# A change to a kernel

A Trainium2 kernel in Tile. Each change is traced through the code before it is run; then its result is given, and at the end why.

## The inputs

From the reference program:

~~~python
D_MODEL = 2048
BATCH = 1
SEQ = 128
DEPTH = 1
DEC_BATCH = 1
DEC_SEQ = 512
PAST_LEN = 128
GRID_W = 64
H_A = 16
HEAD_A = 64
W_A = H_A * HEAD_A
H_B = 16
W_B = 1024
BLK_B = W_B // H_B
CONV_W = 4
CONV_PAD_L = 2
CONV_PAD_R = CONV_W - 1 - CONV_PAD_L
LORA_DEC = 96
LORA_ICLR = 96
LORA_VRES = 64
LRU_C = 8.0
RMS_EPS = 1e-6
GN_EPS = 64e-5
N_IN = 4 * W_A + 2 * W_B + 2 * D_MODEL
SPLITS = (W_A, 2 * W_A, 3 * W_A, 4 * W_A, 4 * W_A + W_B, 4 * W_A + 2 * W_B, 4 * W_A + 2 * W_B + D_MODEL)
kernel_name = 'bidir_rwkv7_rglru_prefix_diffusion_step'
_drawn_inputs = setup_inputs
def setup_inputs(seed: int = 0) -> dict:
    key = jax.random.key(seed)
    ks = iter(jax.random.split(key, 48))
    L, D = DEPTH, D_MODEL
    def nrm(shape, s):
        return jax.random.normal(next(ks), shape, jnp.float32) * s
    def uni(shape, lo, hi):
        return jax.random.uniform(next(ks), shape, jnp.float32, lo, hi)
    inp = {}
    inp['x_prompt'] = nrm((BATCH, SEQ, D), 1.0)
    inp['x_sample'] = nrm((DEC_BATCH, DEC_SEQ, D), 1.0)
    inp['c'] = nrm((DEC_BATCH, D), 1.0)
    inp['state_rwkv'] = nrm((DEC_BATCH, L, 2, H_A, HEAD_A, HEAD_A), 0.5)
    inp['state_lru'] = nrm((DEC_BATCH, L, 2, W_B), 0.5)
    inp['c_ctx'] = nrm((D,), 1.0)
    inp['norm_g'] = 1.0 + nrm((L, D), 0.1)
    inp['ada_w'] = nrm((L, D, 3 * D), 0.5 * D ** -0.5)
    inp['ada_b'] = nrm((L, 3 * D), 0.02)
    inp['w_in'] = nrm((L, D, N_IN), D ** -0.5)
    inp['mu_rkv'] = uni((L, 3, W_A), 0.0, 1.0)
    inp['dec_w0'] = uni((L, 2, W_A), -3.0, 1.0)
    inp['dec_w1'] = nrm((L, 2, D, LORA_DEC), D ** -0.5)
    inp['dec_w2'] = nrm((L, 2, LORA_DEC, W_A), 0.5 * LORA_DEC ** -0.5)
    inp['iclr_w0'] = nrm((L, 2, W_A), 0.5)
    inp['iclr_w1'] = nrm((L, 2, D, LORA_ICLR), D ** -0.5)
    inp['iclr_w2'] = nrm((L, 2, LORA_ICLR, W_A), 0.5 * LORA_ICLR ** -0.5)
    inp['vres_w0'] = nrm((L - 1, W_A), 0.5)
    inp['vres_w1'] = nrm((L - 1, D, LORA_VRES), D ** -0.5)
    inp['vres_w2'] = nrm((L - 1, LORA_VRES, W_A), 0.5 * LORA_VRES ** -0.5)
    inp['k_k'] = 0.85 + nrm((L, W_A), 0.05)
    inp['k_a'] = 1.0 + nrm((L, W_A), 0.05)
    inp['r_k'] = nrm((L, H_A, HEAD_A), 0.1)
    inp['lnx_g'] = 1.0 + nrm((L, W_A), 0.1)
    inp['lnx_b'] = nrm((L, W_A), 0.02)
    inp['w_out_a'] = nrm((L, W_A, D), W_A ** -0.5)
    inp['conv_w'] = nrm((L, CONV_W, W_B), CONV_W ** -0.5)
    inp['conv_b'] = nrm((L, W_B), 0.02)
    inp['gr_w'] = nrm((L, 2, H_B, BLK_B, BLK_B), BLK_B ** -0.5)
    inp['gr_b'] = nrm((L, 2, W_B), 0.02)
    inp['gi_w'] = nrm((L, 2, H_B, BLK_B, BLK_B), BLK_B ** -0.5)
    inp['gi_b'] = nrm((L, 2, W_B), 0.02)
    a_root = uni((L, 2, W_B), 0.9, 0.999) ** (1.0 / LRU_C)
    inp['lru_lambda'] = jnp.log(a_root) - jnp.log1p(-a_root)
    inp['w_out_b'] = nrm((L, W_B, D), W_B ** -0.5)
    inp['w_out'] = nrm((L, D, D), D ** -0.5)
    inp['final_g'] = 1.0 + nrm((D,), 0.1)
    return inp
def setup_inputs(seed=0):
    import zlib
    import numpy as np
    out = dict(_drawn_inputs(seed))
    spreads = {}
    factors = {'state_rwkv': 6.058,
     'lnx_g': 5.235,
     'lnx_b': 29.386,
     'gr_b': 8.0,
     'gi_b': 7.472,
     'state_lru': 2.947}
    for name, (base, spread) in spreads.items():
        noise = np.random.default_rng([zlib.crc32(name.encode()), seed]).standard_normal(out[name].shape)
        drawn = base * np.exp(spread * noise) if base else spread * noise
        out[name] = __import__('jax').numpy.asarray(drawn.astype(out[name].dtype))
    for name, factor in factors.items():
        out[name] = (out[name] * factor).astype(out[name].dtype)
    return out
~~~

## The kernel

This version passes the check below. Parts that the changes do not touch are left out, as marked.

~~~python
from contextlib import ExitStack
import math
import numpy as np
import concourse.bass as bass
import concourse.tile as tile
from concourse import mybir
from concourse._compat import with_exitstack
F32 = mybir.dt.float32
F32R = mybir.dt.float32r
AF = mybir.ActivationFunctionType
ALU = mybir.AluOpType
PSUM = bass.MemoryType.PSUM
DRAM = bass.MemoryType.DRAM
P = 128
D = 2048
KT = D // P
WA = 1024
NT = WA // P
TS = 512
TP = 128
T = TS + TP
HT = T // 2
CH = 64
NC = T // CH
LR = 96
PACE = 0.55
SLOT = 660
RMS_EPS = 1e-6
GN_EPS = 64e-5
DECAY = math.exp(-0.5)
PAR = ["mu0", "mu1", "mu2", "k_k", "k_a", "r_k", "lnx_g", "lnx_b", "cw0", "cw1", "cw2", "cw3", "conv_b",
       "dw0", "dw1", "iw0", "iw1", "grb0", "grb1", "gib0", "gib1", "lam0", "lam1", "h00", "h01"]
NPAR = len(PAR)
C_ID, C_ONE, C_BLK, C_MSK, C_SEL, C_SCAN = 0, 128, 256, 384, 640, 642
C_END = C_SCAN + T
HB = CH // 2
NB = 4 * NC
def _consts():
    c = np.zeros((P, C_END), np.float32)
    p = np.arange(P)
    j = (p % CH)[:, None]
    t = np.arange(CH)[None, :]
    c[:, C_ID:C_ID + P] = np.eye(P)
    c[:, C_ONE:C_ONE + P] = 1.0
    c[:, C_BLK:C_BLK + P] = (p[:, None] // CH == p[None, :] // CH)
    c[:, C_MSK:C_MSK + 256] = np.concatenate([j < t, j <= t, j > t, j >= t], 1)
    c[:, C_SEL:C_SEL + 2] = p[:, None] % 32 == np.arange(2)[None, :]
    c[:, C_SCAN:C_SCAN + T] = np.arange(T)[None, :] % CH != 0
    return c
def _lay_out(inp):
    f = {k: np.asarray(v) for k, v in inp.items()}
    a = {}
    x = np.concatenate([f["x_sample"][0], f["x_prompt"][0]], 0)
    a["xt"] = x.T.reshape(KT, P, T).transpose(1, 0, 2)
    def wtiles(w, m):
        k, n = w.shape
        return w.reshape(k // (8 * P), 8, P, n // m, m).transpose(3, 0, 2, 1, 4).reshape(n // m, k // (8 * P), P, 8 * m)
    a["w_in"] = wtiles(f["w_in"][0], P)
    a["w_a"] = wtiles(f["w_out_a"][0], P)
    a["w_b"] = wtiles(f["w_out_b"][0], P)
    a["w_o"] = wtiles(f["w_out"][0], P)
    lw1 = np.concatenate([f["dec_w1"][0, 0], f["dec_w1"][0, 1], f["iclr_w1"][0, 0], f["iclr_w1"][0, 1]], 1)
    lw1 = lw1.reshape(4, 4, P, 3, P).transpose(0, 3, 2, 1, 4).reshape(6, 2, P, 4 * P)
    a["lw1"] = lw1.transpose(0, 2, 1, 3).reshape(6, P, 8 * P)
    a["lw2"] = np.stack([f["dec_w2"][0, 0], f["dec_w2"][0, 1], f["iclr_w2"][0, 0], f["iclr_w2"][0, 1]], 1)
    w = f["ada_w"][0].reshape(4, 4, P, 3, 4, 512)
    a["ada_w"] = w.transpose(3, 4, 0, 2, 1, 5).reshape(3, 4, 4, P, 4 * 512)
    a["ada_b"] = f["ada_b"][0].reshape(3, KT, P).transpose(2, 0, 1)
    a["cond"] = np.stack([f["c"][0], f["c_ctx"]], 1).reshape(KT, P, 2).transpose(1, 0, 2)
    a["gains"] = np.stack([f["norm_g"][0], f["final_g"]], 0).reshape(2, KT, P).transpose(2, 0, 1)
    par = [f["mu_rkv"][0, 0], f["mu_rkv"][0, 1], f["mu_rkv"][0, 2], f["k_k"][0], f["k_a"][0], f["r_k"][0].reshape(-1),
           f["lnx_g"][0], f["lnx_b"][0], *f["conv_w"][0], f["conv_b"][0], *f["dec_w0"][0], *f["iclr_w0"][0],
           *f["gr_b"][0], *f["gi_b"][0], *f["lru_lambda"][0], *f["state_lru"][0, 0]]
    a["par"] = np.stack(par, 0).reshape(NPAR, NT, P).transpose(2, 0, 1)
    g = np.zeros((4, NT, P, P), np.float32)
    for n, w in enumerate((f["gr_w"][0, 0], f["gr_w"][0, 1], f["gi_w"][0, 0], f["gi_w"][0, 1])):
        w = w.reshape(NT, 2, CH, CH)
        g[n, :, :CH, :CH] = w[:, 0]
        g[n, :, CH:, CH:] = w[:, 1]
    a["gw"] = g.transpose(1, 2, 0, 3)
    s = f["state_rwkv"][0, 0].reshape(2, NT, 2, CH, CH)
    a["s0"] = s.transpose(1, 2, 4, 0, 3).reshape(NT, P, 2, CH)
    a["cst"] = _consts()
    return {k: np.ascontiguousarray(v) for k, v in a.items()}
OUTS = {"y_out": (KT, P, T), "s_out": (NT, P, 2, CH), "h_out": (P, 2, NT)}
@with_exitstack
def step_kernel(ctx: ExitStack, tc: tile.TileContext, xt, w_in, w_a, w_b, w_o, lw1, lw2, ada_w, ada_b, cond, gains,
                par, gw, s0, cst, y_out, s_out, h_out):
    nc = tc.nc
    V, S, G, PE = nc.vector, nc.scalar, nc.gpsimd, nc.tensor
    ctx.enter_context(tc.manual_schedule())
    keep = ctx.enter_context(tc.tile_pool(name="keep", bufs=1))
    wpool = ctx.enter_context(tc.tile_pool(name="wpool", bufs=3))
    dram = ctx.enter_context(tc.tile_pool(name="dram", bufs=1, space=DRAM))
    pp = ctx.enter_context(tc.tile_pool(name="pp", bufs=2, space=PSUM))
    pr = ctx.enter_context(tc.tile_pool(name="pr", bufs=4, space=PSUM))
    def ps2():
        return pp.tile([P, 2, 512], F32, tag="pj", name="pj")
    def ps1():
        return pr.tile([P, 512], F32, tag="rw", name="rw")
    c = keep.tile([P, C_END], F32, name="c")
    nc.sync.dma_start(c, cst)
    ident, ones, blk = c[:, C_ID:C_ID + P], c[:, C_ONE:C_ONE + P], c[:, C_BLK:C_BLK + P]
    sel = c[:, C_SEL:C_SEL + 2]
    smask = c[:, C_SCAN:C_SCAN + T]
    pt = keep.tile([P, NPAR, NT], F32, name="pt")
    gn = keep.tile([P, 2, KT], F32, name="gn")
    adb = keep.tile([P, 3, KT], F32, name="adb")
    mod = keep.tile([P, 3, KT, 2], F32, name="mod")
    hfin = keep.tile([P, 2, NT], F32, name="hfin")
    epsr = keep.tile([P, 2], F32, name="epsr")
    dv = keep.tile([P, 19, NT], F32, name="dv")
    sp4 = keep.tile([P, 2, NT], F32, name="sp4")
    sp4n = keep.tile([P, 2, NT], F32, name="sp4n")
    def pc(name, i):
        k = PAR.index(name)
        return pt[:, k, i:i + 1]
    def dc(k, i):
        return dv[:, k, i:i + 1]
    def derive(pool):
        V.tensor_scalar(dv[:, 0:3], pt[:, 0:3], -1.0, 1.0, ALU.mult, ALU.add)
        V.tensor_scalar(dv[:, 3:6], pt[:, 0:3], 0.25, None, ALU.mult)
        V.tensor_scalar(dv[:, 6:9], pt[:, 0:3], 0.5, None, ALU.mult)
        kb = PAR.index("dw0")
        V.tensor_scalar(dv[:, 9:17], pt[:, kb:kb + 8], 0.5, None, ALU.mult)
# ... lines 126 to 128 left out
        t0, t1, t2 = (pool.tile([P, 2, NT], F32, name=f"t{k}") for k in range(3))
        S.activation(t0, lam, AF.Abs)
        S.activation(t0, t0, AF.Exp, scale=-1.0)
# ... lines 132 to 146 left out
    def later(n, fn):
        waiting.append([n, fn])
    def advance():
        for w in waiting:
            w[0] -= 1
        for w in [w for w in waiting if w[0] <= 0]:
            waiting.remove(w)
            w[1]()
    def step(queue):
        while queue:
            try:
                next(queue[0])
                return
            except StopIteration:
                queue.pop(0)
    def tick():
        pace[0] += pace[1]
        while pace[0] >= 1.0:
            pace[0] -= 1.0
            advance()
            step(side)
            step(back)
    def drain():
        while side or back:
            advance()
            step(side)
            step(back)
        while waiting:
            advance()
    stream = []
    def add(ap, nk):
        r = []
        for h in range(nk // 8):
            for q in range(2):
                stream.append((ap[h], q))
                r.append(len(stream) - 1)
        return r
# ... lines 184 to 189 left out
    M_AFTER = 2
# ... lines 191 to 210 left out
    def fetch(j):
        while pos[0] < min(j, len(stream)):
            ap, q = stream[pos[0]]
            if q == 0:
                r = wpool.tile([P, 8 * P], F32, tag="wr", name="wr", bufs=2)
                nc.sync.dma_start(r, ap)
                raws[pos[0]] = raws[pos[0] + 1] = r
            pos[0] += 1
    def split(j):
        while pos[1] < min(j, len(stream)):
            k = pos[1]
            r = raws.pop(k)[:, 4 * P * stream[k][1]:4 * P * (stream[k][1] + 1)]
            h = wpool.tile([P, 4 * P], F32R, tag="wh", name="wh")
            lo = wpool.tile([P, 4 * P], F32R, tag="wl", name="wl")
            S.activation(h, r, AF.Copy)
            V.tensor_tensor(lo, r, h.bitcast(F32), ALU.subtract)
            parts[k] = (h, lo)
            pos[1] += 1
    def piece(j, xs, hs, k0, nk, ticks=True):
        fetch(j + 4)
        split(j + 3)
        h, lo = parts.pop(j)
        for q in range(4):
            k = k0 + q
            xh, xl = xs[k]
            wh, wl = h[:, q * P:(q + 1) * P], lo[:, q * P:(q + 1) * P]
            for a, (w, x) in enumerate(((wh, xh), (wh, xl), (wl, xh))):
                for s in range(2):
                    PE.matmul(hs[s][:, :HT], w, x[:, s * HT:(s + 1) * HT],
                              start=(k == 0 and a == 0), stop=(k == nk - 1 and a == 2))
            if ticks:
                tick()
    def product(key, xs):
        js = jobs[key]
        ps = ps2()
        for n, j in enumerate(js):
            piece(j, xs, [ps[:, 0], ps[:, 1]], 4 * n, 4 * len(js))
        return ps
    def halves(t):
        return t[:, :T].rearrange("p (a b) -> p a b", a=2)
    def chunks(t, n=CH):
        return t[:, :T].rearrange("p (c n) -> p c n", n=n)
    xs = []
    for k in range(KT):
        xs.append((keep.tile([P, T], F32R, name=f"xh{k}"), keep.tile([P, T], F32R, name=f"xl{k}")))
    mstack = ExitStack()
    sc = mstack.enter_context(tc.tile_pool(name="cpool", bufs=1)).tile([P, KT, 32], F32, name="sc")
    def modulation(third, n, pool, bufs, ps):
        pm = ps()
        for g in range(4):
            wt = pool.tile([P, 4, 512], F32, tag="adaw", name="adaw", bufs=bufs)
            nc.sync.dma_start(wt, ada_w[third, n, g].rearrange("p (q c) -> p q c", q=4))
            yield
            for q in range(4):
                PE.matmul(pm[32 * q:32 * q + 32, :], sc[:, 4 * g + q], wt[:, q], start=(g == 0), stop=(g == 3),
                          skip_group_check=True, tile_position=(0, 32 * q))
        ms = pool.tile([P, 512], F32, tag="ms", name="ms", bufs=2)
        S.activation(ms, pm, AF.Copy)
        yield
        pq = ps()
        for b in range(4):
            PE.matmul(pq[:, 2 * b:2 * b + 2], ms[:, P * b:P * (b + 1)], sel, start=True, stop=True)
        bias = adb[:, third, 4 * n:4 * n + 4].unsqueeze(2).to_broadcast([P, 4, 2])
        V.tensor_tensor(mod[:, third, 4 * n:4 * n + 4], pq[:, 0:8].rearrange("p (b s) -> p b s", s=2), bias, ALU.add)
    hid_raw = []
    with tc.tile_pool(name="start", bufs=1) as st:
        ct = st.tile([P, KT, 2], F32, name="ct")
        nc.sync.dma_start(ct, cond)
        xr = st.tile([P, KT, T], F32, name="xr")
        for k in range(0, KT, 4):
            nc.sync.dma_start(xr[:, k:k + 4], xt[:, k:k + 4])
        for t, a in ((gn, gains), (adb, ada_b), (pt, par)):
            nc.gpsimd.dma_start(t, a)
        V.memset(epsr[:, 0:1], RMS_EPS)
        V.memset(epsr[:, 1:2], GN_EPS)
        V.memset(sc, 0.0)
        S.activation(sc[:, :, 0:2], ct, AF.Silu)
        pss = [ps1(), ps1()]
        for k in range(KT):
            sq = st.tile([P, T], F32, tag="sq", name="sq", bufs=2)
            S.activation(sq, xr[:, k], AF.Square)
            for s in range(2):
                PE.matmul(pss[s][:, :HT], ones, sq[:, s * HT:(s + 1) * HT], start=(k == 0), stop=(k == KT - 1))
        rstd = st.tile([P, T], F32, name="rstd")
        for s in range(2):
            S.activation(rstd[:, s * HT:(s + 1) * HT], pss[s][:, :HT], AF.Sqrt, bias=epsr[:, 0:1], scale=1.0 / D)
        V.reciprocal(rstd, rstd)
        for k in range(KT):
            V.tensor_tensor(xr[:, k], xr[:, k], rstd, ALU.mult)
        derive(st)
# ... lines 301 to 319 left out
    thl = [[dram.tile([P, T], F32, name=f"thl{i}_{w}") for w in range(4)] for i in range(NT)]
    yad = [dram.tile([P, T], F32, name=f"yad{i}") for i in range(NT)]
    ybd = [dram.tile([P, T], F32, name=f"ybd{i}") for i in range(NT)]
    thm = [dram.tile([P, T], F32, name=f"thm{i}") for i in range(2 * KT)]
    early = {}
    with tc.tile_pool(name="lru", bufs=1) as lp:
        def slot(name):
            return lp.tile([P, SLOT], F32, tag="ls", name=name, bufs=20)
        w2 = lp.tile([LR, 4, WA], F32, name="w2")
# ... lines 329 to 345 left out
        def lora(i):
            for w in range(4):
                th = slot("th")
                for s in range(2):
                    p_ = ps1()
                    PE.matmul(p_[:, :HT], w2[:, w, i * P:(i + 1) * P], hid[w][:LR, s * HT:(s + 1) * HT],
                              start=True, stop=True)
                    S.activation(th[:, s * HT:(s + 1) * HT], p_[:, :HT], AF.Tanh, scale=0.5, bias=dc(9 + w, i))
                later(2, lambda w=w, th=th: nc.sync.dma_start(thl[i][w], th[:, :T]))
                yield
        def lru(i, xb, sg):
            o1 = TS + 3
            gwt = lp.tile([P, 4, P], F32, tag="gwt", name="gwt", bufs=2)
# ... lines 359 to 413 left out
        def gates():
            for n in range(4):
                yield from modulation(2, n, lp, 2, ps1)
                yield
# ... lines 418 to 441 left out
    mpool = ctx.enter_context(tc.tile_pool(name="mpool", bufs=1))
    scr = [[[dram.tile([4, NC, HB, HB], F32, name=f"scr{i}_{d}_{w}") for w in range(3)] for d in range(2)]
           for i in range(2)]
    with tc.tile_pool(name="rwkv", bufs=1) as rp:
        def slot(name):
            return rp.tile([P, SLOT], F32, tag="rs", name=name, bufs=13)
# ... lines 448 to 474 left out
        qm = [rp.tile([P, NC, CH], F32, name=f"qm{d}") for d in range(2)]
        xn, xi = (rp.tile([P, HB, HB], F32, name=n) for n in ("xn", "xi"))
        for t in (*qm, xn, xi):
            G.memset(t, 0.0)
        NV = 64 + NB
        def hd(e):
            return slice(CH * e, CH * e + CH)
        ready = {}
        def load(i, d):
            th = []
            for w in (d, 2 + d):
                t = slot("th")
                nc.sync.dma_start(t[:, :T], thl[i][w])
                th.append(t)
            return th
        def cumulate(t, d):
            V.tensor_scalar(t[:, :T], t[:, :T], 1.0, None, ALU.add)
            cum = slot("cum")
            ca, cb = cum[:, :T], t[:, :T]
            if d:
                ca, cb = ca[:, ::-1], cb[:, ::-1]
            V.tensor_tensor_scan(ca, smask, cb, 0.0, ALU.mult, ALU.add)
            return cum
        def normed(i, k):
            th = load(i, 0)
            nk = slot("nk")
            V.tensor_scalar(nk[:, :T], k[:, :T], dc(18, i), None, ALU.mult)
            q = slot("q")
            S.activation(q[:, :T], nk[:, :T], AF.Square)
            yield
            yield
            pq = [ps1(), ps1()]
            for s in range(2):
                PE.matmul(pq[s][:, :HT], blk, q[:, s * HT:(s + 1) * HT], start=True, stop=True)
            for s in range(2):
                S.activation(q[:, s * HT:(s + 1) * HT], pq[s][:, :HT], AF.Sqrt)
            yield
            th[0] = cumulate(th[0], 0)
            yield
            V.tensor_scalar(q[:, :T], q[:, :T], 1e-12, None, ALU.max)
            for s in range(2):
                h = slice(s * HT, (s + 1) * HT)
                V.reciprocal(q[:, h], q[:, h])
                yield
            V.tensor_tensor(nk[:, :T], nk[:, :T], q[:, :T], ALU.mult)
            ready[i] = (nk, th)
        def rwkv(i, r, k, v):
            while i not in ready:
                yield
            nk, th = ready.pop(i)
            pcs = rp.tile([P, 8, 4], F32, tag="pcs", name="pcs", bufs=1)
            vc = rp.tile([P, NC, CH], F32, tag="vc", name="vc", bufs=1)
            st4s = [rp.tile([P, NC, 2, 2, CH], F32, tag=f"st4{d}", name="st4") for d in range(2)]
            rbs = [rp.tile([P, NC, CH], F32, tag=f"rb{d}", name="rb") for d in range(2)]
            toks = [rp.tile([P, NC, 2, CH], F32, tag=f"tok{d}", name="tok") for d in range(2)]
            ats = [None, None]
            bks = [None, None]
            kd_ = [None, None]
            kds = [None]
            def powers(d):
                cum = th[2 * d]
                pw = slot("pw")
                pv_ = pw[:, :NC * 65].rearrange("p (c n) -> p c n", n=65)
                pin = pv_[:, :, 1:65] if d == 0 else pv_[:, :, 0:64]
                pex = pv_[:, :, 0:64] if d == 0 else pv_[:, :, 1:65]
                G.memset(pv_[:, :, 0:1] if d == 0 else pv_[:, :, 64:65], 1.0)
                S.activation(pin, chunks(cum), AF.Exp, scale=-0.5 * DECAY)
                S.activation(cum[:, :T], cum[:, :T], AF.Exp, scale=0.5 * DECAY)
                pe_ = pv_[:, :, 64] if d == 0 else pv_[:, :, 0]
# ... lines 544 to 550 left out
            def keys(d):
                t = th[2 * d + 1]
                kd = slot("kd")
                V.tensor_scalar(kd[:, :T], t[:, :T], 1.0, dc(17, i), ALU.subtract, ALU.mult)
                V.scalar_tensor_tensor(kd[:, :T], kd[:, :T], 1.0, k[:, :T], ALU.add, ALU.mult)
                kd_[d] = kd
            def rates(d):
                t = th[2 * d + 1]
                V.scalar_tensor_tensor(t[:, :T], t[:, :T], 1.0, nk[:, :T], ALU.add, ALU.mult)
            def over(d, e):
                if e == 0:
                    bks[d] = rp.tile([P, NC, 2, CH], F32, tag="bk", name="bk", bufs=1)
                sl, cum = hd(e), th[2 * d]
                V.scalar_tensor_tensor(bks[d][sl, :, e], chunks(th[2 * d + 1])[sl], -0.5, chunks(cum)[sl], ALU.mult,
                                       ALU.mult)
                V.tensor_tensor(bks[d][sl, :, 1 - e], chunks(kd_[d])[sl], chunks(cum)[sl], ALU.mult)
            def decayed(d, e, pin, pex):
                sl = hd(e)
                V.tensor_tensor(st4s[d][sl, :, e, 0], chunks(nk)[sl], pex[sl], ALU.mult)
                V.tensor_tensor(st4s[d][sl, :, e, 1], chunks(r)[sl], pin[sl], ALU.mult)
            def pairs(d, n0, first, second):
                nn = min(4, NC - n0)
                st4, bk = st4s[d], bks[d]
                pa, pb = ps1() if first else None, ps1() if second else None
                for n in range(n0, n0 + nn):
                    x = P * (n - n0)
                    for e in range(2):
                        rhs = st4[hd(e), n, e].rearrange("p a t -> p (a t)")
                        if first:
                            PE.matmul(pa[hd(e), x:x + P], bk[hd(e), n, e], rhs, start=True, stop=True)
                        if second:
                            PE.matmul(pb[hd(1 - e), x:x + P], bk[hd(e), n, 1 - e], rhs, start=True, stop=True)
                m = nn * P
                mb = mask[d].unsqueeze(1).to_broadcast([P, nn, 2, CH])
                if first:
                    pav = pa[:, :m].rearrange("p (c a t) -> p c a t", a=2, t=CH)
                    V.tensor_tensor(chunks(ats[d])[:, n0:n0 + nn], pav[:, :, 0], mb[:, :, 0], ALU.mult)
                    V.tensor_tensor(rbs[d][:, n0:n0 + nn], pav[:, :, 1], mb[:, :, 1], ALU.mult)
                for e in range(2 if second else 0):
                    so = hd(1 - e)
                    V.tensor_tensor(st4[so, n0:n0 + nn, e],
                                    pb[so, :m].rearrange("p (c a t) -> p c a t", a=2, t=CH), mb[so], ALU.mult)
            def turned(d, n0):
                pt_ = [ps1(), ps1()]
                for n in range(n0, n0 + 5):
                    for e in range(2):
                        y = CH * (n - n0)
                        PE.transpose(pt_[e][:, y:y + CH], bks[d][hd(e), n].rearrange("p a t -> p (a t)"),
                                     ident[hd(e), hd(e)])
                for e in range(2):
                    S.activation(toks[d][:, n0:n0 + 5, e], pt_[e][:, :HT].rearrange("p (c t) -> p c t", t=CH), AF.Copy)
            def send(d):
                for e in range(2):
                    for b in range(2):
                        p0 = CH * e + HB * b
                        nc.sync.dma_start(sa[d][0][2 * e + b].rearrange("n r c -> r n c"),
                                          chunks(ats[d])[p0:p0 + HB, :, HB * b:HB * (b + 1)])
            sa = scr[i % 2]
            pin, pex = powers(0)
            keys(0)
            yield
            pv = [ps1(), ps1()]
            for n in range(NC):
                o = pv[n // 5]
                x = CH * (n % 5)
                for e in range(2):
                    PE.matmul(o[hd(1 - e), x:x + CH], v[hd(e), n * CH:(n + 1) * CH], ident[hd(e), hd(e)], start=True,
                              stop=True)
            for s in range(2):
                S.activation(vc[:, 5 * s:5 * s + 5], pv[s][:, :HT].rearrange("p (c n) -> p c n", n=CH), AF.Copy)
            rates(0)
            decayed(0, 0, pin, pex)
            yield
# ... lines 624 to 626 left out
            over(0, 1)
            kds[0] = kd_[0]
            th += load(i, 1)
            yield
            ats[0] = slot("at")
            pairs(0, 0, True, True)
            yield
            turned(0, 0)
# ... lines 635 to 658 left out
            send(1)
            V.tensor_tensor(kds[0][:, :T], kds[0][:, :T], kd_[1][:, :T], ALU.add)
            V.scalar_tensor_tensor(kds[0][:, :T], kds[0][:, :T], pc("r_k", i), r[:, :T], ALU.mult, ALU.mult)
            yield
            nc.sync.dma_start(xi[64:NV], sa[1][0].rearrange("g n r c -> (g n) r c"))
            pairs(1, 0, False, True)
            yield
            turned(1, 0)
            yield
            S.activation(xn[64:NV], xi[64:NV].rearrange("p t j -> p j t"), AF.Copy)
            S.activation(xi[0:NV], xn[0:NV].rearrange("p j t -> p t j"), AF.Copy)
            yield
            rest = [lambda: turned(1, 5), lambda: pairs(1, 4, False, True), lambda: pairs(1, 8, False, True)]
            for j in range(1, HB - 1):
                m = HB - 1 - j
                t = rp.tile([P, 240], F32, tag="tmp", name="tmp", bufs=1)[:NV, :m * j].rearrange("p (t s) -> p t s", s=j)
                V.tensor_tensor(t, xn[:NV, j, j + 1:].unsqueeze(2).to_broadcast([NV, m, j]),
                                xi[:NV, j, :j].unsqueeze(1).to_broadcast([NV, m, j]), ALU.mult)
                V.tensor_tensor(xi[:NV, j + 1:, :j], xi[:NV, j + 1:, :j], t, ALU.add)
                if j % 3 == 0:
                    if rest and j % 6 == 3:
                        rest.pop(0)()
                    yield
            G.memset(xi[:NV].rearrange("p t s -> p (t s)")[:, ::HB + 1], 1.0)
            S.activation(xn[:NV], xi[:NV].rearrange("p t s -> p s t"), AF.Copy)
            yield
            for d in range(2):
                for w, x in ((1, xi), (2, xn)):
                    nc.sync.dma_start(sa[d][w].rearrange("g n r c -> (g n) r c"), x[64 * d:64 * d + NB])
            yield
            yield
# ... lines 690 to 717 left out
            for n in range(NC):
                for d in range(2):
                    for e in range(2):
                        f0, s0_ = CH * e + HB * d, CH * e + HB * (1 - d)
                        PE.matmul(pz[d][f0:f0 + HB, HB * n:HB * (n + 1)], zt[s0_:s0_ + HB, d, n],
                                  qm[d][s0_:s0_ + HB, n, HB * (1 - d):HB * (2 - d)], start=True, stop=True,
                                  tile_position=(s0_, f0))
            for d in range(2):
                for e in range(2):
                    f0 = CH * e + HB * d
                    S.activation(qm[d][f0:f0 + HB, :, HB * (1 - d):HB * (2 - d)],
                                 pz[d][f0:f0 + HB, :HT].rearrange("p (n c) -> p n c", c=HB), AF.Copy)
            ysum = slot("ysum")
            yc = chunks(ysum)
            sc_ = rp.tile([P, 4, CH], F32, tag="sc", name="sc_", bufs=2)
            nc.sync.dma_start(sc_[:, 0:2], s0[i])
            G.memset(sc_[:, 2:4], 0.0)
            def values(s):
                svt = rp.tile([P, 4, 2, CH], F32, tag="sv", name="svt", bufs=2)
                for e in range(2):
                    G.tensor_copy(svt[hd(1 - e), 0, e], vc[hd(1 - e), s])
                    G.tensor_copy(svt[hd(1 - e), 1, e], vc[hd(1 - e), 7 - s])
                    if s < 2:
                        G.tensor_copy(svt[hd(1 - e), 2, e], vc[hd(1 - e), 8 + s])
                        G.tensor_copy(svt[hd(1 - e), 3, e], vc[hd(1 - e), 9 - s])
                return svt
            svt = values(0)
            for e in range(2):
                S.activation(svt[hd(e), :, e], sc_[hd(e)], AF.Copy)
            yield
            for s in range(8):
                np_ = 4 if s < 2 else 2
                ch = [s, 7 - s, 8 + s, 9 - s][:np_]
                px, py = ps1(), ps1()
                for x in range(np_):
                    for e in range(2):
                        PE.matmul(px[hd(e), x * CH:(x + 1) * CH], st4s[x % 2][:, ch[x], e, 0], svt[:, x, e],
                                  start=True, stop=True)
                for x in range(np_):
                    for e in range(2):
                        PE.matmul(py[hd(e), x * CH:(x + 1) * CH], svt[:, x, e], st4s[x % 2][:, ch[x], e, 1],
                                  start=(x == 0), stop=False, skip_group_check=True)
                xt_ = rp.tile([P, 4, CH], F32, tag="xt", name="xt_", bufs=1)
                S.activation(xt_[:, :np_], px[:, :np_ * CH].rearrange("p (a n) -> p a n", n=CH), AF.Copy)
                if s < 7:
                    svn = values(s + 1)
                yield
                pu = ps1()
                for x in range(np_):
                    for e in range(2):
                        PE.matmul(pu[hd(e), x * CH:(x + 1) * CH], qm[x % 2][hd(e), ch[x]], xt_[hd(e), x], start=True,
                                  stop=True)
                for e in range(2):
                    src = pu[hd(e), :np_ * CH].rearrange("p (a n) -> p a n", n=CH)
                    if e:
                        S.activation(svt[hd(e), :np_, e], src, AF.Copy)
                    else:
                        V.tensor_copy(svt[hd(e), :np_, e], src)
                yield
                if s < 7:
                    pn = ps1()
                    for x in range(np_):
                        for e in range(2):
                            PE.matmul(pn[hd(e), x * CH:(x + 1) * CH], toks[x % 2][:, ch[x], e], svt[:, x, e],
                                      start=True, stop=True)
                for x in range(np_):
                    for e in range(2):
                        PE.matmul(py[hd(e), x * CH:(x + 1) * CH], svt[hd(e), x, e], rbs[x % 2][hd(e), ch[x]],
                                  start=False, stop=True, skip_group_check=True)
                if s < 7:
                    so_ = rp.tile([P, 4, CH], F32, tag="sc", name="sc_", bufs=2)
                    V.tensor_tensor(so_[:, :np_], sc_[:, :np_], pn[:, :np_ * CH].rearrange("p (a n) -> p a n", n=CH),
                                    ALU.add)
                    V.tensor_tensor(so_[:, :np_], so_[:, :np_],
                                    pcs[:, s, :np_].unsqueeze(2).to_broadcast([P, np_, CH]), ALU.mult)
                    sc_ = so_
                    if s == 1:
                        later(1, lambda sc_=sc_: nc.sync.dma_start(s_out[i], sc_[:, 2:4]))
                    svt = svn
                    nn = 4 if s == 0 else 2
                    for e in range(2):
                        S.activation(svt[hd(e), :nn, e], sc_[hd(e), :nn], AF.Copy)
                pys = py[:, :np_ * CH].rearrange("p (a n) -> p a n", n=CH)
                o = yc[:, s:8 - s:7 - 2 * s] if s < 4 else yc[:, s:(6 - s if s < 7 else None):7 - 2 * s]
                if s < 4:
                    V.tensor_copy(o, pys[:, 0:2])
                else:
                    V.tensor_tensor(o, o, pys[:, 0:2], ALU.add)
                if s == 0:
# ... lines 807 to 809 left out
                yield
            back.append(norm(i, ysum, kds[0], v))
        def norm(i, ysum, kds, v):
            pm, pb = [ps1(), ps1()], [ps1(), ps1()]
            for s in range(2):
                PE.matmul(pm[s][:, :HT], blk, ysum[:, s * HT:(s + 1) * HT], start=True, stop=True)
                PE.matmul(pb[s][:, :HT], blk, kds[:, s * HT:(s + 1) * HT], start=True, stop=True)
            sq = slot("gsq")
            for s in range(2):
                h = slice(s * HT, (s + 1) * HT)
                V.scalar_tensor_tensor(ysum[:, h], pm[s][:, :HT], -1.0 / CH, ysum[:, h], ALU.mult, ALU.add)
                V.tensor_tensor(v[:, h], v[:, h], pb[s][:, :HT], ALU.mult)
            S.activation(sq[:, :T], ysum[:, :T], AF.Square)
            yield
            pm = [ps1(), ps1()]
            for s in range(2):
                PE.matmul(pm[s][:, :HT], blk, sq[:, s * HT:(s + 1) * HT], start=True, stop=True)
            for s in range(2):
                S.activation(sq[:, s * HT:(s + 1) * HT], pm[s][:, :HT], AF.Sqrt, scale=1.0 / CH, bias=epsr[:, 1:2])
            yield
            for s in range(2):
                h = slice(s * HT, (s + 1) * HT)
                V.reciprocal(sq[:, h], sq[:, h])
                yield
            V.scalar_tensor_tensor(ysum[:, :T], ysum[:, :T], pc("lnx_g", i), sq[:, :T], ALU.mult, ALU.mult)
            V.scalar_tensor_tensor(ysum[:, :T], ysum[:, :T], pc("lnx_b", i), v[:, :T], ALU.add, ALU.add)
            while i not in gate_a:
                yield
            ga = gate_a.pop(i)
            V.scalar_tensor_tensor(ysum[:, :T], ysum[:, :T], 0.5, ga[:, :T], ALU.mult, ALU.mult)
            later(2, lambda: nc.sync.dma_start(yad[i], ysum[:, :T]))
        def merge_gate(j):
            ps = product(("m", j), xs)
            t = mpool.tile([P, T], F32, tag="g", name="g")
            S.activation(halves(t), ps[:, :, :HT], AF.Tanh, scale=0.5)
            later(2, lambda: nc.sync.dma_start(thm[j], t))
        pace[:] = [0.0, PACE]
        rkv = {}
# ... lines 848 to 869 left out
    with tc.tile_pool(name="outp", bufs=1) as op:
        ab_ = {}
        def branches():
            for n, src in (("b", ybd), ("a", yad)):
                for i in range(NT):
                    t = op.tile([P, T], F32, tag="yr", name="yr", bufs=4)
                    nc.sync.dma_start(t, src[i])
                    h, lo = op.tile([P, T], F32R, name=f"y{n}h{i}"), op.tile([P, T], F32R, name=f"y{n}l{i}")
                    S.activation(h, t, AF.Copy)
                    V.tensor_tensor(lo, t, h.bitcast(F32), ALU.subtract)
                    ab_[n, i] = (h, lo)
                    yield
# ... lines 882 to 886 left out
        for n in range(KT):
            ta, tb = (op.tile([P, T], F32, tag="yr", name="thx", bufs=4) for _ in range(2))
            nc.sync.dma_start(ta, thm[n])
            nc.sync.dma_start(tb, thm[KT + n])
            ps = product(("b", n), [ab_["b", i] for i in range(NT)])
            V.scalar_tensor_tensor(halves(tb), halves(tb), 1.0, ps[:, :, :HT], ALU.add, ALU.mult)
            ps = product(("a", n), [ab_["a", i] for i in range(NT)])
            V.scalar_tensor_tensor(halves(ta), halves(ta), 1.0, ps[:, :, :HT], ALU.add, ALU.mult)
            V.tensor_tensor(ta, ta, tb, ALU.add)
            h, lo = xs[n]
            S.activation(h, ta, AF.Copy)
            V.tensor_tensor(lo, ta, h.bitcast(F32), ALU.subtract)
    with tc.tile_pool(name="fin", bufs=1) as fp:
        gh = fp.tile([P, KT, 2], F32, name="gh")
        V.tensor_scalar(gh, mod[:, 2], 0.5, None, ALU.mult)
        out = []
        acc = fp.tile([P, T], F32, name="acc")
        for n in range(KT):
            o = fp.tile([P, T], F32, name=f"o{n}")
            nc.sync.dma_start(o, xt[:, n])
            ps = product(("o", n), xs)
            V.scalar_tensor_tensor(o[:, :HT], ps[:, 0, :HT], gh[:, n, 0:1], o[:, :HT], ALU.mult, ALU.add)
            V.scalar_tensor_tensor(o[:, HT:TS], ps[:, 1, :TS - HT], gh[:, n, 0:1], o[:, HT:TS], ALU.mult, ALU.add)
            V.scalar_tensor_tensor(o[:, TS:], ps[:, 1, TS - HT:HT], gh[:, n, 1:2], o[:, TS:], ALU.mult, ALU.add)
            if n == 0:
                S.activation(acc, o, AF.Square)
            else:
                t = fp.tile([P, T], F32, tag="fsq", name="fsq", bufs=2)
# ... lines 915 to 920 left out
        rs = fp.tile([P, T], F32, name="rs")
# ... lines 922 to 926 left out
def kernel(**inputs):
# ... lines 928 to 931 left out
    args = {k: nc.dram_tensor(k, a.shape, mybir.dt.from_np(a.dtype), kind="ExternalInput").ap()
            for k, a in arrays.items()}
    args.update({k: nc.dram_tensor(k, s, F32, kind="ExternalOutput").ap() for k, s in OUTS.items()})
# ... lines 935 to 943 left out
~~~

## The check

Each version is built for the chip and then run in the instruction-level simulator with its race detector on. The run must end, and the outputs must be finite and agree with the reference within bounds. A version can fail by a data race, a semaphore race, a deadlock, NaN or inf, wrong values, a read of memory that it has not written, or a refusal by the build. The simulator fills memory that was never written with NaN and refuses most reads of bytes that still belong to an earlier tile. Tile gives a tile its slot at its first write; tiles of one tag take their slots in the order in which the code first writes them, while other ready work may be reordered; a deadlock over slots is found when the kernel is built.

## Change 1, to the kernel above

~~~diff
--- before.py
+++ after.py
@@ -223,7 +223,7 @@
             h = wpool.tile([P, 4 * P], F32R, tag="wh", name="wh")
             lo = wpool.tile([P, 4 * P], F32R, tag="wl", name="wl")
             S.activation(h, r, AF.Copy)
-            V.tensor_tensor(lo, r, h.bitcast(F32), ALU.subtract)
+            G.tensor_tensor(lo, r, h.bitcast(F32), ALU.subtract)
             parts[k] = (h, lo)
             pos[1] += 1
     def piece(j, xs, hs, k0, nk, ticks=True):
@@ -506,16 +506,20 @@
             pq = [ps1(), ps1()]
             for s in range(2):
                 PE.matmul(pq[s][:, :HT], blk, q[:, s * HT:(s + 1) * HT], start=True, stop=True)
-            for s in range(2):
-                S.activation(q[:, s * HT:(s + 1) * HT], pq[s][:, :HT], AF.Sqrt)
-            yield
+            yield
+            for s in range(2):
+                V.tensor_scalar(q[:, s * HT:(s + 1) * HT], pq[s][:, :HT], 1e-24, None, ALU.max)
             th[0] = cumulate(th[0], 0)
-            yield
-            V.tensor_scalar(q[:, :T], q[:, :T], 1e-12, None, ALU.max)
+            y = slot("y")
+            S.activation(y[:, :T], q[:, :T], AF.Abs_reciprocal_sqrt)
+            for s in range(2):
+                S.activation(pq[s][:, :HT], y[:, s * HT:(s + 1) * HT], AF.Square)
+            yield
+            yield
             for s in range(2):
                 h = slice(s * HT, (s + 1) * HT)
-                V.reciprocal(q[:, h], q[:, h])
-                yield
+                V.scalar_tensor_tensor(q[:, h], pq[s][:, :HT], -0.5, q[:, h], ALU.mult, ALU.mult)
+            V.scalar_tensor_tensor(q[:, :T], q[:, :T], 1.5, y[:, :T], ALU.add, ALU.mult)
             V.tensor_tensor(nk[:, :T], nk[:, :T], q[:, :T], ALU.mult)
             ready[i] = (nk, th)
         def rwkv(i, r, k, v):
@@ -523,7 +527,7 @@
                 yield
             nk, th = ready.pop(i)
             pcs = rp.tile([P, 8, 4], F32, tag="pcs", name="pcs", bufs=1)
-            vc = rp.tile([P, NC, CH], F32, tag="vc", name="vc", bufs=1)
+            sv = rp.tile([P, 20, 2, CH], F32, tag="sv", name="sv", bufs=1)
             st4s = [rp.tile([P, NC, 2, 2, CH], F32, tag=f"st4{d}", name="st4") for d in range(2)]
             rbs = [rp.tile([P, NC, CH], F32, tag=f"rb{d}", name="rb") for d in range(2)]
             toks = [rp.tile([P, NC, 2, CH], F32, tag=f"tok{d}", name="tok") for d in range(2)]
@@ -611,13 +615,19 @@
             yield
             pv = [ps1(), ps1()]
             for n in range(NC):
-                o = pv[n // 5]
-                x = CH * (n % 5)
+                o = pv[n // 8]
+                x = CH * (n % 8)
                 for e in range(2):
                     PE.matmul(o[hd(1 - e), x:x + CH], v[hd(e), n * CH:(n + 1) * CH], ident[hd(e), hd(e)], start=True,
                               stop=True)
-            for s in range(2):
-                S.activation(vc[:, 5 * s:5 * s + 5], pv[s][:, :HT].rearrange("p (c n) -> p c n", n=CH), AF.Copy)
+            for e in range(2):
+                o = hd(1 - e)
+                p0 = pv[0][o].rearrange("p (c n) -> p c n", n=CH)
+                p1 = pv[1][o, :TP].rearrange("p (c n) -> p c n", n=CH)
+                S.activation(sv[o, 0:8, e], p0, AF.Copy)
+                S.activation(sv[o, 15:7:-1, e], p0, AF.Copy)
+                S.activation(sv[o, 16:18, e], p1, AF.Copy)
+                S.activation(sv[o, 19:17:-1, e], p1, AF.Copy)
             rates(0)
             decayed(0, 0, pin, pex)
             yield
@@ -732,18 +742,14 @@
             sc_ = rp.tile([P, 4, CH], F32, tag="sc", name="sc_", bufs=2)
             nc.sync.dma_start(sc_[:, 0:2], s0[i])
             G.memset(sc_[:, 2:4], 0.0)
-            def values(s):
-                svt = rp.tile([P, 4, 2, CH], F32, tag="sv", name="svt", bufs=2)
+            def at(s, x):
+                return 8 * x + s if x < 2 else 12 + 2 * x + s
+            def put(s, n, src):
                 for e in range(2):
-                    G.tensor_copy(svt[hd(1 - e), 0, e], vc[hd(1 - e), s])
-                    G.tensor_copy(svt[hd(1 - e), 1, e], vc[hd(1 - e), 7 - s])
-                    if s < 2:
-                        G.tensor_copy(svt[hd(1 - e), 2, e], vc[hd(1 - e), 8 + s])
-                        G.tensor_copy(svt[hd(1 - e), 3, e], vc[hd(1 - e), 9 - s])
-                return svt
-            svt = values(0)
-            for e in range(2):
-                S.activation(svt[hd(e), :, e], sc_[hd(e)], AF.Copy)
+                    S.activation(sv[hd(e), s:s + 9:8, e], src[hd(e), 0:2], AF.Copy)
+                    if n > 2:
+                        S.activation(sv[hd(e), 16 + s:19 + s:2, e], src[hd(e), 2:4], AF.Copy)
+            put(0, 4, sc_)
             yield
             for s in range(8):
                 np_ = 4 if s < 2 else 2
@@ -751,38 +757,31 @@
                 px, py = ps1(), ps1()
                 for x in range(np_):
                     for e in range(2):
-                        PE.matmul(px[hd(e), x * CH:(x + 1) * CH], st4s[x % 2][:, ch[x], e, 0], svt[:, x, e],
+                        PE.matmul(px[hd(e), x * CH:(x + 1) * CH], st4s[x % 2][:, ch[x], e, 0], sv[:, at(s, x), e],
                                   start=True, stop=True)
                 for x in range(np_):
                     for e in range(2):
-                        PE.matmul(py[hd(e), x * CH:(x + 1) * CH], svt[:, x, e], st4s[x % 2][:, ch[x], e, 1],
+                        PE.matmul(py[hd(e), x * CH:(x + 1) * CH], sv[:, at(s, x), e], st4s[x % 2][:, ch[x], e, 1],
                                   start=(x == 0), stop=False, skip_group_check=True)
                 xt_ = rp.tile([P, 4, CH], F32, tag="xt", name="xt_", bufs=1)
                 S.activation(xt_[:, :np_], px[:, :np_ * CH].rearrange("p (a n) -> p a n", n=CH), AF.Copy)
-                if s < 7:
-                    svn = values(s + 1)
                 yield
                 pu = ps1()
                 for x in range(np_):
                     for e in range(2):
                         PE.matmul(pu[hd(e), x * CH:(x + 1) * CH], qm[x % 2][hd(e), ch[x]], xt_[hd(e), x], start=True,
                                   stop=True)
-                for e in range(2):
-                    src = pu[hd(e), :np_ * CH].rearrange("p (a n) -> p a n", n=CH)
-                    if e:
-                        S.activation(svt[hd(e), :np_, e], src, AF.Copy)
-                    else:
-                        V.tensor_copy(svt[hd(e), :np_, e], src)
+                put(s, np_, pu[:, :np_ * CH].rearrange("p (a n) -> p a n", n=CH))
                 yield
                 if s < 7:
                     pn = ps1()
                     for x in range(np_):
                         for e in range(2):
-                            PE.matmul(pn[hd(e), x * CH:(x + 1) * CH], toks[x % 2][:, ch[x], e], svt[:, x, e],
+                            PE.matmul(pn[hd(e), x * CH:(x + 1) * CH], toks[x % 2][:, ch[x], e], sv[:, at(s, x), e],
                                       start=True, stop=True)
                 for x in range(np_):
                     for e in range(2):
-                        PE.matmul(py[hd(e), x * CH:(x + 1) * CH], svt[hd(e), x, e], rbs[x % 2][hd(e), ch[x]],
+                        PE.matmul(py[hd(e), x * CH:(x + 1) * CH], sv[hd(e), at(s, x), e], rbs[x % 2][hd(e), ch[x]],
                                   start=False, stop=True, skip_group_check=True)
                 if s < 7:
                     so_ = rp.tile([P, 4, CH], F32, tag="sc", name="sc_", bufs=2)
@@ -793,10 +792,7 @@
                     sc_ = so_
                     if s == 1:
                         later(1, lambda sc_=sc_: nc.sync.dma_start(s_out[i], sc_[:, 2:4]))
-                    svt = svn
-                    nn = 4 if s == 0 else 2
-                    for e in range(2):
-                        S.activation(svt[hd(e), :nn, e], sc_[hd(e), :nn], AF.Copy)
+                    put(s + 1, 4 if s == 0 else 2, sc_)
                 pys = py[:, :np_ * CH].rearrange("p (a n) -> p a n", n=CH)
                 o = yc[:, s:8 - s:7 - 2 * s] if s < 4 else yc[:, s:(6 - s if s < 7 else None):7 - 2 * s]
                 if s < 4:
@@ -810,28 +806,38 @@
                 yield
             back.append(norm(i, ysum, kds[0], v))
         def norm(i, ysum, kds, v):
-            pm, pb = [ps1(), ps1()], [ps1(), ps1()]
+            pm = [ps1(), ps1()]
             for s in range(2):
                 PE.matmul(pm[s][:, :HT], blk, ysum[:, s * HT:(s + 1) * HT], start=True, stop=True)
+            sq = slot("gsq")
+            for s in range(2):
+                h = slice(s * HT, (s + 1) * HT)
+                V.scalar_tensor_tensor(ysum[:, h], pm[s][:, :HT], 1.0 / CH, ysum[:, h], ALU.mult, ALU.subtract)
+            S.activation(sq[:, :T], ysum[:, :T], AF.Square)
+            yield
+            pb = [ps1(), ps1()]
+            for s in range(2):
                 PE.matmul(pb[s][:, :HT], blk, kds[:, s * HT:(s + 1) * HT], start=True, stop=True)
-            sq = slot("gsq")
             for s in range(2):
                 h = slice(s * HT, (s + 1) * HT)
-                V.scalar_tensor_tensor(ysum[:, h], pm[s][:, :HT], -1.0 / CH, ysum[:, h], ALU.mult, ALU.add)
                 V.tensor_tensor(v[:, h], v[:, h], pb[s][:, :HT], ALU.mult)
-            S.activation(sq[:, :T], ysum[:, :T], AF.Square)
             yield
             pm = [ps1(), ps1()]
             for s in range(2):
                 PE.matmul(pm[s][:, :HT], blk, sq[:, s * HT:(s + 1) * HT], start=True, stop=True)
-            for s in range(2):
-                S.activation(sq[:, s * HT:(s + 1) * HT], pm[s][:, :HT], AF.Sqrt, scale=1.0 / CH, bias=epsr[:, 1:2])
-            yield
+            y = slot("gy")
             for s in range(2):
                 h = slice(s * HT, (s + 1) * HT)
-                V.reciprocal(sq[:, h], sq[:, h])
-                yield
-            V.scalar_tensor_tensor(ysum[:, :T], ysum[:, :T], pc("lnx_g", i), sq[:, :T], ALU.mult, ALU.mult)
+                S.activation(y[:, h], pm[s][:, :HT], AF.Abs_reciprocal_sqrt, scale=1.0 / CH, bias=epsr[:, 1:2])
+            S.activation(sq[:, :T], y[:, :T], AF.Square, scale=math.sqrt(0.5 / CH))
+            yield
+            yield
+            for s in range(2):
+                h = slice(s * HT, (s + 1) * HT)
+                V.scalar_tensor_tensor(sq[:, h], pm[s][:, :HT], CH * GN_EPS, sq[:, h], ALU.add, ALU.mult)
+            V.scalar_tensor_tensor(y[:, :T], sq[:, :T], 1.5, y[:, :T], ALU.subtract, ALU.mult)
+            yield
+            V.scalar_tensor_tensor(ysum[:, :T], ysum[:, :T], pc("lnx_g", i), y[:, :T], ALU.mult, ALU.mult)
             V.scalar_tensor_tensor(ysum[:, :T], ysum[:, :T], pc("lnx_b", i), v[:, :T], ALU.add, ALU.add)
             while i not in gate_a:
                 yield
~~~

### Trace

1. The diff, in order.
- `split`: the `lo` subtraction moves from Vector to GpSimd; tags `wr`, `wh`, `wl`.
- `normed`: Sqrt and reciprocal become `Abs_reciprocal_sqrt` plus one Newton step; new `slot("y")` (tag `rs`); `pq` is held over three yields and rewritten by ScalarE.
- `rwkv`: `vc` (`[P, 10, 64]`) goes; `sv` becomes one `[P, 20, 2, CH]` tile with bufs=1 instead of `[P, 4, 2, CH]` with bufs=2.
- `pv` is packed 8 + 2 chunks per bank, with four copies per `e` into `sv`, two reversed.
- Scan: `values` goes; `at` and `put` index `sv`.
- `norm`: `pb` moves one step later, signs flip, Newton step, new `slot("gy")`, `pm` held over two yields.

2. `G.tensor_tensor(lo, r, h.bitcast(F32), ...)`: does an operand lie in PSUM? `r`, `h`, `lo` are all `wpool` tiles, in SBUF. GpSimd may read and write these, so this closes. It may contend for the shared port, which costs time only.

3. Newton step in `normed`. `q = max(ss, 1e-24)`, `y ≈ q^-1/2`, `pq = y²`. Then `q = -0.5·y²·q`, and `(q + 1.5)·y` is the correct refinement. At the floor, `y = 1e12` and `y² = 1e24`, finite in fp32. The ScalarE write to `pq` is a 4-byte dtype in PSUM, which is legal, and each Vector instruction takes one PSUM tensor. Closed.

4. Signs in `norm`. `ysum = mean - y`, the negated centred value. `sq = y²·0.5/CH`, since the scale is squared. `(pm + CH·GN_EPS)·sq = 0.5·y²·(var + eps)`. Subtracting 1.5 gives minus the refinement, and the product with negated `ysum` restores the sign. Closed.

5. `pv` packing. n=0..7 fill columns 0..511 of `pv[0]`; n=8, 9 fill 0..127 of `pv[1]`. The reads are `pv[0][o]` (512 columns) and `pv[1][o, :TP]` with TP = 128. All the bytes read are written. Each matmul stays inside one bank.

6. Indices of `sv`. `15:7:-1` puts chunk c at 15-c, and `19:17:-1` puts chunk 8 at 19 and chunk 9 at 18.
- s=0: `at` gives 0, 8, 16, 18, holding chunks 0, 7, 8, 9; `ch` is [0, 7, 8, 9]. Match.
- s=1: 1, 9, 17, 19, holding 1, 6, 9, 8; `ch` is [1, 6, 9, 8]. Match.
- s=4: 4 and 12, holding chunks 4 and 3. Match.
- s=7: 7 and 15, holding 7 and 0. Match.
- `put` writes `s:s+9:8` = {s, s+8}; at s=7, {7, 15}. `16+s:19+s:2` = {16+s, 18+s}, at most 19. In bounds.
The `hd(e)` half is written by `put`, the other half by the `pv` copies. No read goes without a writer.

7. Does `put(s, ...)` overwrite state before its use? px and the first py group read `sv[:, at(s, x), e]` earlier in program order, and Tile orders the overwrite after those reads. Then `pn` and the second py group read the new values, as before. Closed.

8. PSUM slots: can `pq`, held over yields, starve `pr` with its 4 slots? Beside the scan, `pq` holds two; px and py hold two; px is released by its copy before `pu` needs a slot; later py and `pn` hold two. At most four are live. `norm` no longer wants four at once. The queueing of `normed` and lines 690 to 717 are left out, so this does not close fully, but the printed lines show no cycle.

9. Slots of `rs`: bufs stays 13 while `y` and `gy` are added. Peak liveness rests partly on lines left out. It remains a possible slot deadlock, not a shown one.

10. Space. The new `sv` is 20·2·64·4 = 10240 bytes per partition. Removed: `vc` 2560 and `svt` 2·2048 = 4096. Growth is 3584 bytes, and the pool is large, so the total during the `rwkv` pool is added up.
- `keep`: c 1282·4 = 5128; pt 800; gn 128; adb 192; mod 384; hfin 64; epsr 8; dv 608; sp4 and sp4n 128: 7440. `xs` is 32 tiles of 2560 = 81920. Sum 89360.
- `wpool`: wr 2·4096, wh 3·2048, wl 3·2048 = 20480. Running 109840.
- `mpool`: g 2560. Running 112400.
- `rwkv` pool before: slots 13·2640 = 34320; qm 5120; xn and xi 8192; pcs 128; vc 2560; st4 two tags of 10240 = 20480; rb 5120; tok 10240; bk 5120; tmp 960; sc 2048; sv 4096; xt 1024. Sum 99408.
Total before: 211808 bytes. After: 215392 bytes.

11. Against which limit? The Trainium skill (SBUF — State Buffer) gives 224 KiB active minus 16 KiB of DMA-descriptor scratch, about 208 KiB usable: 229376 - 16384 = 212992 bytes. Before, the printed tiles leave 1184 bytes, less than one more 2640-byte slot, so the passing code agrees with the limit. After, they exceed it by 2400 bytes.

12. Could anything lower the sum? `cpool` and the `start` and `lru` pools are not counted. `keep`, `wpool` and `mpool` are entered on `ctx` and stay open, since `product` and `xs` are used later in `outp` and `fin`. All tags in `rp` share one pool opened with bufs=1, and the diff shrinks no other tag. Lines left out inside the pool can add tiles (`zt` if not a slot) but cannot remove the printed ones. The question stays open only by how strictly the allocator holds to 208 KiB.

13. Weighing: index arithmetic, signs, PSUM coverage and operand rules close. Slot pressure in `rs` and `pr` is possible only. The space overflow holds on every schedule and is met at build time, before any simulation. The forecast is that the build refuses the kernel because the `rwkv` pool no longer fits in SBUF.

Verdict before the run: the build refuses it (chance of passing: 17 in 100).

### Result

The version was refused by the build.

~~~text
ValueError: Not enough space for pool "rwkv" with 100.78125 kb per partition, max_allocated=0 in MemoryType.SB. There was 98.03125 kb per partition left
  Pool allocated at kernel.py:445
  line 942, in kernel: step_kernel(tc, **args)
~~~

## Trying a fix

Steps 10 to 12 found it: the message gives pool "rwkv" 100.78125 kb against 98.03125 kb left, 2.75 short. `sv` grew to 20 entries, though chunk s's value half serves both directions at different steps; ten entries give back 5 kb and keep the in-place design.

~~~diff
--- before.py
+++ after.py
@@ -528,5 +528,5 @@
             nk, th = ready.pop(i)
             pcs = rp.tile([P, 8, 4], F32, tag="pcs", name="pcs", bufs=1)
-            sv = rp.tile([P, 20, 2, CH], F32, tag="sv", name="sv", bufs=1)
+            sv = rp.tile([P, NC, 2, CH], F32, tag="sv", name="sv", bufs=1)
             st4s = [rp.tile([P, NC, 2, 2, CH], F32, tag=f"st4{d}", name="st4") for d in range(2)]
             rbs = [rp.tile([P, NC, CH], F32, tag=f"rb{d}", name="rb") for d in range(2)]
@@ -626,7 +626,5 @@
                 p1 = pv[1][o, :TP].rearrange("p (c n) -> p c n", n=CH)
                 S.activation(sv[o, 0:8, e], p0, AF.Copy)
-                S.activation(sv[o, 15:7:-1, e], p0, AF.Copy)
-                S.activation(sv[o, 16:18, e], p1, AF.Copy)
-                S.activation(sv[o, 19:17:-1, e], p1, AF.Copy)
+                S.activation(sv[o, 8:10, e], p1, AF.Copy)
             rates(0)
             decayed(0, 0, pin, pex)
@@ -744,10 +742,12 @@
             G.memset(sc_[:, 2:4], 0.0)
             def at(s, x):
-                return 8 * x + s if x < 2 else 12 + 2 * x + s
+                return (s, 7 - s, 8 + s, 9 - s)[x]
             def put(s, n, src):
+                a = slice(s, 8 - s, 7 - 2 * s) if s < 4 else slice(s, 6 - s if s < 7 else None, 7 - 2 * s)
+                b = slice(8, 10) if s == 0 else slice(9, 7, -1)
                 for e in range(2):
-                    S.activation(sv[hd(e), s:s + 9:8, e], src[hd(e), 0:2], AF.Copy)
+                    S.activation(sv[hd(e), a, e], src[hd(e), 0:2], AF.Copy)
                     if n > 2:
-                        S.activation(sv[hd(e), 16 + s:19 + s:2, e], src[hd(e), 2:4], AF.Copy)
+                        S.activation(sv[hd(e), b, e], src[hd(e), 2:4], AF.Copy)
             put(0, 4, sc_)
             yield
~~~

The pool falls to 95.78125 kb, leaving 2.25. Each step uses two distinct sample entries; at the turn from s=3 to s=4 they swap direction, and `put` follows every read of step 3. Value halves stay intact. The new `y` and `gy` start after another slot's last use, so the peak should hold. What remains are the unprinted PSUM holds, negative steps on ScalarE writes and the GpSimd subtraction into float32r, none yet built; success is likely. Chance of passing: 77 in 100.

The patched version passed the check.

The run confirms that the smaller `sv` fits and that the changed scan gives right values; the patched version was not run on a chip. The patch cures the fault for the check. It gives up separate entries for the two directions: `put` now also waits for the `py` reads at the turn from s=3 to s=4 and, which the forecast leaves out, for entries 8 and 9 from s=0 to s=1.

## Why change 1 failed

The build adds up each SBUF pool per partition, with each tile or slot rounded up to a multiple of 32 bytes, and refuses a pool larger than what the open SBUF pools leave. The message and the tile shapes show this: the printed tiles reach the stated size exactly once each of the 13 slots of 2640 bytes counts as 2656. Before the change the pool was 99616 bytes, and 768 to spare protected it.

On a chip. The build refuses this version, so no program exists and nothing reaches a chip.

The trace in hindsight. The forecast was right; steps 10 to 12 decided it.
- Step 10: "slots 13·2640 = 34320" is charged as 34528, so "Sum 99408" is 99616. "Running 112400" is 112448 with `c` and `epsr` rounded. "Total before: 211808" is 212064 and "After: 215392" is 215648.
- Step 11: "leave 1184 bytes" is 768, and "exceed it by 2400 bytes" is 2816.

Rounding of `c` and `epsr` explains the 48 bytes missing outside the pool; the other 160, between 112448 + 100384 and 212992, are not accounted for by printed lines.

Steps 8, 9 and 12 leaned on left-out lines. The patched version keeps the 13 slots with `y` and `gy`, and the 4 `rw` banks, so the doubts of steps 8 and 9 are settled for the check. It also keeps what steps 2 to 5 closed. The 20-entry indices of step 6 were replaced in the patched version.

To carry over. When a change adds or enlarges tiles in an SBUF pool, add up every SBUF pool still open, in bytes per partition: for each tag its largest tile, rounded up to a multiple of 32 bytes, times its bufs. Then compare the growth with the bytes left.
